# A change to a kernel

A Trainium2 kernel in Tile for eight cores. Each change is traced through the code before it is run; then its result is given, and at the end why.

## The inputs

From the reference program:

~~~python
D_MODEL = 1024
BATCH = 1
SEQ = 256
DEPTH = 2
HEAD_DIM = 64
H_SB = 4
H_DSA = 4
H_IDX = 4
D_IDX = 64
TOPK_MAX = 256
H_SW = 8
KV_SW = 2
WINDOW = 128
BLOCK = 128
N_BRANCH = 3
N_BUCKETS = 32
MAX_DISTANCE = 128
N_MEM = 256
H_X = 4
XHEAD_DIM = 128
D_FF_DENSE = (11 * D_MODEL) // 4
N_EXPERTS = 8
TOP_K_EXPERTS = 2
D_FF_EXPERT = (7 * D_MODEL) // 2
N_DENSE_LAYERS = (DEPTH + 1) // 2
N_MOE_LAYERS = DEPTH // 2
EPS = 1e-6
IN_SIZES = (
    H_SB * HEAD_DIM, H_SB * HEAD_DIM, H_SB * HEAD_DIM,
    H_DSA * HEAD_DIM, HEAD_DIM, HEAD_DIM,
    H_IDX * D_IDX, D_IDX, H_IDX,
    H_SW * HEAD_DIM, KV_SW * HEAD_DIM, KV_SW * HEAD_DIM,
    N_BRANCH * D_MODEL,
)
N_IN = sum(IN_SIZES)
kernel_name = 'hybrid_gated_sb_dsa_swa_moe'
_drawn_inputs = setup_float32
def setup_float32(seed: int = 0) -> dict:
    key = jax.random.key(0)
    ks = iter(jax.random.split(key, 32))
    D = D_MODEL
    def nrm(shape, scale):
        return jax.random.normal(next(ks), shape, jnp.float32) * scale
    def gain(shape):
        return 1.0 + nrm(shape, 0.02)
    w_a = H_SB * HEAD_DIM
    w_b = H_DSA * HEAD_DIM
    w_c = H_SW * HEAD_DIM
    w_x = H_X * XHEAD_DIM
    return {
        'x': nrm((BATCH, SEQ, D), 1.0),
        'mem': nrm((BATCH, N_MEM, D), 1.0),
        'rel_bias': nrm((N_BUCKETS, H_DSA + H_SW), 0.2),
        'norm_mix': gain((DEPTH, D)),
        'w_in': nrm((DEPTH, D, N_IN), D ** -0.5),
        'b_gate': nrm((DEPTH, N_BRANCH, D), 0.02),
        'qn_dsa': gain((DEPTH, HEAD_DIM)),
        'kn_dsa': gain((DEPTH, HEAD_DIM)),
        'qn_swa': gain((DEPTH, HEAD_DIM)),
        'kn_swa': gain((DEPTH, HEAD_DIM)),
        'sinks': nrm((DEPTH, H_SW), 0.5),
        'w_pa': nrm((DEPTH, w_a, D), w_a ** -0.5),
        'w_pb': nrm((DEPTH, w_b, D), w_b ** -0.5),
        'w_pc': nrm((DEPTH, w_c, D), w_c ** -0.5),
        'w_out': nrm((DEPTH, D, D), D ** -0.5),
        'norm_x': gain((DEPTH, D)),
        'norm_mem': gain((DEPTH, D)),
        'w_xq': nrm((DEPTH, D, w_x), D ** -0.5),
        'w_xkv': nrm((DEPTH, D, 2 * w_x), D ** -0.5),
        'w_xo': nrm((DEPTH, w_x, D), w_x ** -0.5),
        'qn_x': gain((DEPTH, XHEAD_DIM)),
        'kn_x': gain((DEPTH, XHEAD_DIM)),
        'norm_ffn': gain((DEPTH, D)),
        'w_gu_dense': nrm((N_DENSE_LAYERS, D, 2 * D_FF_DENSE), D ** -0.5),
        'w_down_dense': nrm((N_DENSE_LAYERS, D_FF_DENSE, D), D_FF_DENSE ** -0.5),
        'w_router': nrm((N_MOE_LAYERS, D, N_EXPERTS), D ** -0.5),
        'w_gu_moe': nrm((N_MOE_LAYERS, N_EXPERTS, D, 2 * D_FF_EXPERT), D ** -0.5),
        'w_down_moe': nrm((N_MOE_LAYERS, N_EXPERTS, D_FF_EXPERT, D), D_FF_EXPERT ** -0.5),
    }
def setup_float32(seed=0):
    import zlib
    import numpy as np
    out = dict(_drawn_inputs(seed))
    spreads = {}
    factors = {'b_gate': 2.764,
     'qn_dsa': 3.494,
     'kn_dsa': 2.748,
     'qn_swa': 8.0,
     'kn_swa': 8.0,
     'sinks': 16.479,
     'norm_x': 2.776,
     'qn_x': 3.154,
     'kn_x': 8.0}
    for name, (base, spread) in spreads.items():
        noise = np.random.default_rng([zlib.crc32(name.encode()), seed]).standard_normal(out[name].shape)
        drawn = base * np.exp(spread * noise) if base else spread * noise
        out[name] = __import__('jax').numpy.asarray(drawn.astype(out[name].dtype))
    for name, factor in factors.items():
        out[name] = (out[name] * factor).astype(out[name].dtype)
    return out
def setup_inputs():
    return {k: jnp.asarray(v).astype(jnp.bfloat16) for k, v in setup_float32(0).items()}
~~~

## The kernel

This version passes the check below. Parts that the changes do not touch are left out, as marked.

~~~python
import numpy as np
import ml_dtypes
import concourse.bass as bass
from concourse import mybir
F32 = mybir.dt.float32
BF = mybir.dt.bfloat16
ACT = mybir.ActivationFunctionType
ALU = mybir.AluOpType
AX = mybir.AxisListType.X
ds = bass.ds
NEG = -1.0e30
EPS = 1e-6
NSLOT = 25
MOE_A, MOE_B, MOE_C = 8, 11, 22
WARM_A, WARM_B, WARM_C, WARM_D, WARM_E = 3, 8, 6, 5, 3
FILL0, FILL1 = 3, 4
CAP = 48
GROUPS = [list(range(8))]
def input_shard_spec():
    a8 = ("core_a", "core_b", "hbm")
    return {
        "x": (None, a8, None),
# ... lines 23 to 32 left out
def _bucket(n):
    n = np.maximum(n, 0)
    nf = np.maximum(n, 1).astype(np.float32)
    large = 16 + (np.log(nf / np.float32(16)) / np.float32(np.log(8.0)) * np.float32(16)).astype(np.int32)
    return np.where(n < 16, n, np.minimum(large, 31))
# ... lines 38 to 65 left out
def kernel(tc, ins, outs):
    nc = tc.nc
    V, S, G, T, SP = nc.vector, nc.scalar, nc.gpsimd, nc.tensor, nc.sync
# ... lines 69 to 78 left out
    scr1 = nc.dram_tensor("scr1", [70400], BF)
    scr2 = nc.dram_tensor("scr2", [50176], BF)
    from contextlib import ExitStack
    st = ExitStack()
    with st:
# ... lines 84 to 87 left out
        pp = st.enter_context(tc.psum_pool(name="pp", bufs=8))
# ... lines 89 to 97 left out
        class _Wk:
            def tile(self, shape, dt, name):
                return wk_.tile(shape, dt, name=name, tag=share.get(name, name))
        wk = _Wk()
        def ps(shape, dt=F32):
            return pp.tile(shape, dt, name="ps", tag="ps")
        rowsn = cp.tile([16, 128], BF, name="rowsn")
        S.dma_start(out=rowsn[:], in_=ins["norm_mix"][:, :].rearrange("l (k p) -> (l k) p", p=128))
        xo = wk.tile([32, 1024], BF, name="kvb")
        SP.dma_start(out=xo[:], in_=ins["x"][0, :, :])
        identb = cp.tile([128, 128], BF, name="identb")
        SP.dma_start(out=identb[:], in_=identb_d[:, :])
        cfa = cp.tile([128, 512], F32, name="cfa")
        ONES = cp.tile([128, 128], F32, name="ones")
        V.memset(ONES[:], 1.0)
        ONES = ONES[:]
        NONES = cp.tile([128, 128], F32, name="nones")
        V.memset(NONES[:], -1.0)
        NONES = NONES[:]
        IDENT, BD, SMAT, NTRI = [cfa[:, 128 * i : 128 * i + 128] for i in range(4)]
        oht = cp.tile([33, 2, 512], BF, name="oht")
        S.dma_start(out=oht[:], in_=oh_d[:, :, :])
        rb = cp.tile([33, 5], BF, name="rb")
# ... lines 121 to 124 left out
        rows = cp.tile([64, 128], BF, name="rows")
# ... lines 126 to 136 left out
        def load(out, in_):
            i = SP.dma_start(out=out, in_=in_)
            if hold:
                tc.add_manual_dep(i.ins, hold[0].ins.name, mybir.DependencyInfo(mybir.DependencyClass.Sync, mybir.DependencyReason.DATA), reason="after the first exchange is ready")
        def slot(shape, name):
            return wp.tile(shape, BF, name=name, tag="ring", bufs=NSLOT)
# ... lines 143 to 160 left out
        def load_M(l):
            t = slot([128, 16, 128], "wM%d" % l)
            for hl in range(2):
                for n, o, m in (("w_pa", 0, 4), ("w_pc", 4, 8), ("w_pb", 12, 4)):
                    load(out=t[64 * hl : 64 * hl + 64, o : o + m], in_=ins[n][l].rearrange("(h d) n -> d h n", d=64))
            return t
        def load_rows(src, name, kt, n, per):
            r = []
            v = src.rearrange("(k p) n -> p k n", p=128)
            for i in range(0, kt, per):
                t = slot([128, per, n], "%s_%d" % (name, i))
                load(out=t[:], in_=v[:, i : i + per, :])
                r += [t[:, j, :] for j in range(per)]
            return r
        def moe_gu(i, q):
            t = slot([128, 8, 256], "mgu%d_%d" % (i, q))
            load(out=t[:], in_=ins["w_gu_moe"][0, 0].rearrange("(k p) n -> p k n", p=128)[:, :, 3584 * q + 256 * i : 3584 * q + 256 * i + 256])
            return t
        def moe_dn(i):
            q, j = divmod(i, 7)
            t = slot([128, 4, 512], "mdn%d" % i)
            src = ins["w_down_moe"][0, 0, 512 * j : 512 * j + 512, 512 * q : 512 * q + 512]
            load(out=t[:], in_=src.rearrange("(k p) n -> p k n", p=128))
            return t
        def moe_slot(i):
            return moe_gu(i // 2, i % 2) if i < 28 else moe_dn(i - 28)
        NGU = 28
        wA0 = load_A(0, (0, 1))
        dcm = cp.tile([128, 256], BF, name="dcm")
        load(out=dcm[:], in_=dcaus_d[:, ds(224 - 32 * pid, 256)])
        sbmask = cp.tile([128, 2, 128], BF, name="sbmask")
        for kt in range(2):
            load(out=sbmask[:, kt, :], in_=sbm_d[:, ds(128 + 128 * blk - 128 * kt, 128)])
        snk = cp.tile([128, 2], BF, name="snk")
        load(out=snk[:], in_=ins["sinks"][:, :].rearrange("l o -> o l").to_broadcast([128, 2]))
        st.enter_context(tc.manual_schedule(engines={mybir.EngineType.PE, mybir.EngineType.DVE, mybir.EngineType.Activation, mybir.EngineType.Pool}))
        epsT = cp.tile([128, 1], F32, name="epsT")
# ... lines 198 to 200 left out
        colsn = cp.tile([128, 16], F32, name="colsn")
        V.tensor_copy(colsn[:], gpn[:])
        cols = cp.tile([128, 64], F32, name="cols")
        nbg = cp.tile([128, 6], F32, name="nbg")
        qg = cp.tile([128, 8], F32, name="qg")
        snkf = cp.tile([128, 2], F32, name="snkf")
        def build_gains():
            gps = ps([128, 64], BF)
            T.transpose(gps[:], rows[:], identb[0:64, 0:64])
            V.tensor_copy(cols[:], gps[:])
            V.tensor_scalar(nbg[:], cols[:, 48:54], -1.0, None, ALU.mult)
            V.tensor_scalar(qg[:, 0:2], cols[:, 54:56], float(128.0 ** -0.5), None, ALU.mult)
            V.tensor_mul(qg[:, 6:8], qg[:, 0:2], cols[:, 56:58])
            V.tensor_scalar(qg[0:64, 2:4], cols[0:64, 62:64], 0.125, None, ALU.mult)
            V.tensor_scalar(qg[0:64, 4:6], cols[0:64, 60:62], 0.125, None, ALU.mult)
            V.tensor_copy(qg[64:128, 4:6], cols[64:128, 60:62])
        def gcol(which, l):
            if which == 0:
                return colsn[:, 8 * l : 8 * l + 8]
            return cols[:, 16 * which - 16 + 8 * l : 16 * which - 16 + 8 * l + 8]
        def rsqrt_to(out, src, n):
            np_ = out.shape[0]
            sp = out.start_partition() if hasattr(out, "start_partition") else 0
            S.activation(out, src, ACT.Ln, bias=epsT[sp : sp + np_, :], scale=1.0 / n)
            S.activation(out, out, ACT.Exp, scale=-0.5)
        class Norm:
            def __init__(self, g):
                self.g = g
                self.s1 = wk.tile([128, 2, 32], F32, name="n_s1")
                self.t1 = wk.tile([128, 8, 32], F32, name="n_t1")
                self.sq = wk.tile([128, 8, 32], F32, name="n_sq")
            def half(self, q, x):
                k = slice(4 * q, 4 * q + 4)
                V.tensor_mul(self.sq[:, k, :], x[:, k, :], x[:, k, :])
                V.tensor_reduce(self.s1[:, q, :], self.sq[:, k, :].rearrange("p k t -> p t k"), AX, ALU.add)
                V.tensor_mul(self.t1[:, k, :], x[:, k, :], self.g[:, k].unsqueeze(2).to_broadcast([128, 4, 32]))
            def end(self, out, warm=0):
# ... lines 238 to 242 left out
                r = wk.tile([128, 32], F32, name="n_r")
                rsqrt_to(r[:], p[:], 1024)
                h = wk.tile([128, 8, 32], F32, name="n_h")
# ... lines 246 to 254 left out
        zero = cp.tile([128, 512], BF, name="zero")
        V.memset(zero[:], 0.0)
        def warmup(n):
            p = ps([128, 512])
            for _ in range(n):
                T.matmul(p[:], zero[:, 0:128], zero[:], start=True, stop=True)
        def gather(out, mine, pattern="R p f -> S p R f", rearrange=False):
            with tc.collective(replica_groups=GROUPS, shared_outs=[out], sems=1) as cc:
                (recv,) = cc.sems
                kw = {"rearrange": pattern} if rearrange else {"repeat": pattern}
                inc = cc.remote_dma_broadcast_einops(out, mine, remote_sem=recv, **kw)
                cc.wait_inc(recv, 16, acquire=[out])
        bias = []
        def bias_write():
            rbx = cp.tile([33, 2, 128], BF, name="rbx")
# ... lines 270 to 273 left out
            f1s = wk.tile([128, 512], BF, name="f1s")
# ... lines 275 to 277 left out
            f2s = wk.tile([128, 384], BF, name="f2s")
            S.copy(f2s[:], f2[:, 0:384])
            bias.extend([f1s, f2s])
        def bias_read():
# ... lines 282 to 286 left out
            bD = cp.tile([128, 256], BF, name="bD")
            bS = cp.tile([128, 256], BF, name="bS")
# ... lines 289 to 294 left out
        xT = w2.tile([128, 8, 32], F32, name="xT")
# ... lines 296 to 299 left out
        hm0 = wk.tile([128, 8, 2, 32], BF, name="hm")
# ... lines 301 to 307 left out
        memt = wk.tile([128, 1024], BF, name="memt")
        load(out=memt[:], in_=ins["mem"][0, :, :])
        def load_kv(l):
            t = slot([128, 8, 256], "wkv%d" % l)
            src = ins["w_xkv"][l].rearrange("(k p) n -> p k n", p=128)
            load(out=t[:, :, 0:128], in_=src[:, :, ds(128 * hq, 128)])
            load(out=t[:, :, 128:256], in_=src[:, :, ds(512 + 128 * hq, 128)])
            wkv.append(t)
# ... lines 316 to 323 left out
        iota = cp.tile([128, CAP], F32, name="iota")
        sob = cp.tile([128, 256], BF, name="sob")
        STRICT, ONESB = sob[:, 0:128], sob[:, 128:256]
        wrt = cp.tile([128, 8, 8], BF, name="wrt")
# ... lines 328 to 343 left out
        def load_A1():
            late["A"] += load_A(1, (3, 4, 5))
            late["M"] = load_M(1)
            late["B"] = [load_rows(ins["w_out"][1][0:256], "wout1a", 2, 1024, 2)]
        def load_B1():
            late["B"] += [
                load_rows(ins["w_xq"][1], "wxq1", 8, 512, 4),
                load_rows(ins["w_xo"][1], "wxo1", 4, 1024, 2),
            ]
            load(out=iota[:], in_=cf_d[:, 512 : 512 + CAP])
            load(out=sob[:], in_=so_d[:, :])
            load(out=wrt[:], in_=ins["w_router"][0].rearrange("(k p) e -> p k e", p=128))
            load_moe(0, MOE_A)
        def load_moe(a, b):
            late.setdefault("moe", []).extend(moe_slot(i) for i in range(a, b))
        def gate(ins_):
            hold[:] = [ins_]
        kvst = {}
        def kv_prep0():
            pm = ps([128, 8, 128], BF)
            for k in range(8):
                T.transpose(pm[:, k, :], memt[:, 128 * k : 128 * k + 128], identb[:])
            mT = wk.tile([128, 8, 128], BF, name="mT")
            S.copy(mT[:], pm[:])
            kvst["mT"] = mT
        def kv_sq0():
            junk = wk.tile([128, 1024], BF, name="mg")
            ssm = cp.tile([128, 1], F32, name="ssm")
            S.activation(junk[:], memt[:], ACT.Square, accum_out=ssm[:])
            rm = cp.tile([128, 1], F32, name="rm")
            rsqrt_to(rm[:], ssm[:], 1024)
            kvst["rm"] = rm
        def kv_prep(l, part):
            if part:
                mg, mhl = kvst[l]
                G.tensor_copy(mhl[:, :, 0, :], mg[:])
                G.tensor_sub(mhl[:, :, 1, :], mg[:], mhl[:, :, 0, :])
                kvst[l] = mhl
                return
            mg = wk.tile([128, 8, 128], F32, name="mg")
            G.tensor_mul(mg[:], kvst["mT"][:], gcol(2, l).unsqueeze(2).to_broadcast([128, 8, 128]))
            mhl = wk.tile([128, 8, 2, 128], BF, name="mhl")
            kvst[l] = (mg, mhl)
        def kv_mm(l):
            mhl = kvst[l]
            pkv = ps([128, 256])
            n = 0
            for k in range(8):
                for hl in range(2):
                    T.matmul(pkv[:], mhl[:, k, hl, :], wkv[l][:, k, :], start=(n == 0), stop=(n == 15))
                    n += 1
            kvst["p"] = pkv
        def kv_finish(l):
            pkv, rm = kvst["p"], kvst["rm"]
            mine = wk.tile([128, 256], F32, name="kvm")
            vhl = mine[:, 128:256].bitcast(BF)
            kj = wk.tile([128, 128], F32, name="kv_k")
            kss = wk.tile([128, 1], F32, name="kv_ss")
# ... lines 402 to 409 left out
            full = cp.tile([128, 8, 256], F32, name="kv", tag="kv")
            return full, mine
        kvs = []
        def attn_layer(l, xT, hm, gnext, wA, wM, get_wB, after_AG, after_E2, after_E1):
# ... lines 414 to 418 left out
            mkv = wk.tile([128, 2, 32], F32, name="mkv")
# ... lines 420 to 424 left out
            hA = wk.tile([128, 8, 8, 2, 32], BF, name="hA")
            kvb = wk.tile([128, 8, 2, 32], F32, name="kvb")
# ... lines 427 to 435 left out
            qs = wk.tile([128, 4, 32], F32, name="qs")
            qi = qs[64:128].rearrange("p h t -> p (h t)")
            qb = qs[0:64].rearrange("p h t -> p (h t)")
            def q_proj(parts):
                pq = ps([128, 4, 2, 32])
                for lo, j in parts:
                    for h in range(4):
                        for k in range(8):
                            T.matmul(pq[lo : lo + 64, h], wA[j][:, k, 64 * h : 64 * h + 64], hm[:, k], start=(k == 0), stop=(k == 7))
                r = slice(parts[-1][0], parts[0][0] + 64)
                return lambda: V.tensor_reduce(qs[r], pq[r].rearrange("p h l t -> p h t l"), AX, ALU.add)
# ... lines 447 to 458 left out
            wid = wk.tile([128, 1], F32, name="wid")
            V.tensor_copy(wid[:], pw[:])
            fillq = []
            def proj(w, c0, m=128):
                box = {}
                def mk(k, hl):
                    def go():
                        if "p" not in box:
                            box["p"] = ps([128, 256])
                        T.matmul(box["p"][0:m, :], w[:, k, c0 : c0 + m], hA[:, :, k, hl, :], start=(k == 0 and hl == 0), stop=(k == 7 and hl == 1))
                    return go
                fillq.extend(mk(k, hl) for k in range(8) for hl in range(2))
                return box
            def fill(n):
                for _ in range(min(n, len(fillq))):
                    fillq.pop(0)()
# ... lines 475 to 477 left out
            def qb_norm():
                sqb2 = wk.tile([64, 128], F32, name="sqb2")
                S.activation(sqb2[:], qb, ACT.Square)
                pss2 = ps([64, 128])
                T.matmul(pss2[:], BD[0:64, 0:64], sqb2[:], start=True, stop=True)
                rqb = wk.tile([64, 128], F32, name="rqb")
                rsqrt_to(rqb[:], pss2[:], 64)
                qbn = wk.tile([64, 128], F32, name="qbn")
                V.scalar_tensor_tensor(qbn[:], qb, qg[0:64, 2 + l : 3 + l], rqb[:], ALU.mult, ALU.mult)
                return qbn
# ... lines 488 to 494 left out
            sqb = wk.tile([64, 256], F32, name="sqb")
            kb = kvb[0:64, :, 1, :]
            S.activation(sqb[:].rearrange("p (r t) -> p r t", t=32), kb, ACT.Square)
            sc = wk.tile([128, 256], F32, name="sc")
            V.tensor_scalar(sc[:], pidx[:], 0.0, wid[:], ALU.max, ALU.mult)
            kbg = wk.tile([64, 256], F32, name="kbg")
# ... lines 501 to 505 left out
            m8 = wk.tile([128, 8], F32, name="m8")
            wrk = wk.tile([128, 256], F32, name="wrk")
            def topk(n0, n1):
                for it in range(n0, n1):
                    src_ = psc if it == 0 else wrk
                    V.max(m8[:], src_[:])
                    V.match_replace(wrk[:], m8[:], src_[:], -3.0e38)
# ... lines 513 to 519 left out
            r2b = wk.tile([64, 256], F32, name="r2b")
            rsqrt_to(r2b[:], pss[:], 64)
            kbn = wk.tile([64, 256], F32, name="kbn")
            G.tensor_mul(kbn[:], kbg[:], r2b[:])
            sq3 = wk.tile([128, 256], F32, name="s_sq")
            S.activation(sq3[:], p2[:], ACT.Square)
            p2g = wk.tile([128, 256], F32, name="p2g")
            S.activation(p2g[:], p2[:], ACT.Copy, scale=qg[:, 4 + l : 5 + l])
            vT = wk.tile([128, 2, 256], F32, name="vT")
# ... lines 529 to 532 left out
            r3 = wk.tile([128, 256], F32, name="s_r")
            rsqrt_to(r3[:], pss3[:], 64)
            qn = wk.tile([64, 256], F32, name="qn")
            kn = wk.tile([64, 256], F32, name="kn")
# ... lines 537 to 540 left out
            qa = wk.tile([64, 128], F32, name="qa")
            ka = wk.tile([64, 256], F32, name="ka")
# ... lines 543 to 554 left out
            madd = wk.tile([128, 256], F32, name="madd")
# ... lines 556 to 561 left out
            def sb_scores(last):
                z = ps([128, 2, 128])
                T.matmul(z[:].rearrange("p a b -> p (a b)"), identb[:], sbmask[:].rearrange("p a b -> p (a b)"), start=True, stop=False)
                for kt in range(2):
                    T.matmul(z[:, kt, :], ka[:, 128 * kt : 128 * kt + 128], qa[:], start=False, stop=(last and kt == 1))
                return z
# ... lines 568 to 577 left out
            mx = wk.tile([128, 2], F32, name="mx")
            V.reduce_max(mx[:, 0:1], pW[:, 0:128], AX)
            V.reduce_max(mx[:, 1:2], pW[:, 128:384], AX)
            nm = wk.tile([128, 2], F32, name="nm")
            V.tensor_scalar(nm[:], mx[:], snkf[:, l : l + 1], -1.0, ALU.max, ALU.mult)
            sd = wk.tile([128, 256], F32, name="sd")
            V.tensor_add(sd[:], pS[:], madd[:])
            dm = wk.tile([128, 1], F32, name="dm")
            V.reduce_max(dm[:], sd[:], AX, negate=True)
            e1 = wk.tile([128, 2, 128], F32, name="e1")
# ... lines 588 to 590 left out
            sw = wk.tile([128, 384], F32, name="sw")
            es = wk.tile([128, 2], F32, name="es")
            sm = wk.tile([128, 2], F32, name="sm")
# ... lines 594 to 596 left out
            dsm = wk.tile([128, 1], F32, name="dsm")
            S.activation(sd[:], sd[:], ACT.Exp, bias=dm[:], accum_out=dsm[:])
            spl = wk.tile([128, 2, 128], F32, name="spl")
            V.scalar_tensor_tensor(spl[:], pz[:], 0.0, e1[:], ALU.max, ALU.add)
            vt = wk.tile([128, 2, 192], F32, name="vt")
# ... lines 602 to 613 left out
            att = wk.tile([128, 2, 128], F32, name="att")
# ... lines 615 to 622 left out
            swT = wk.tile([128, 384], F32, name="swT")
# ... lines 624 to 627 left out
            sdT = wk.tile([128, 256], F32, name="sdT")
            V.tensor_copy(sdT[:], pT2[:])
            om = wk.tile([128, 512], BF, name="om")
            def hilo(c0, c1, src_):
                S.copy(om[0:64, c0:c1], src_)
                return V.tensor_sub(om[64:128, c0:c1], src_, om[0:64, c0:c1])
# ... lines 634 to 649 left out
            oA = wk.tile([128, 8, 384], BF, name="oA")
            oB = wk.tile([128, 8, 128], BF, name="oB")
# ... lines 652 to 660 left out
            gt = wk.tile([128, 3, 256], F32, name="gt")
            for br, b in zip((0, 2, 1), gb):
                fill(max(0, len(fillq) - {0: 32, 2: 16, 1: 0}[br]))
                g_ = gt[:, br, :]
                S.activation(g_, b["p"][:], ACT.Exp, bias=nbg[:, 3 * l + br : 3 * l + br + 1], scale=-1.0)
# ... lines 666 to 677 left out
            mg = wk.tile([128, 256], F32, name="m_a")
            mb = wk.tile([128, 256], F32, name="m_b")
            mc = wk.tile([128, 256], F32, name="m_c")
# ... lines 681 to 684 left out
            mm = wk.tile([128, 8, 2, 32], BF, name="mm")
# ... lines 686 to 691 left out
            mA = wk.tile([128, 8, 2, 32], BF, name="mA")
            mAo, mmi = mA[:].rearrange("p s h t -> p s (h t)"), mm[:].rearrange("p s h t -> p s (h t)")
            if l == 0:
                kv_mm(0)
                kvs.append(kv_finish(0))
                kvo = kvs[0][0][:]
                with tc.collective(replica_groups=GROUPS, shared_outs=[mAo, kvo], sems=2) as cc:
                    cc.remote_dma_broadcast_einops(mAo, mmi, remote_sem=cc.sems[0], rearrange="R p S f -> S p R f")
                    cc.remote_dma_broadcast_einops(kvo, kvs[0][1][:], remote_sem=cc.sems[1], repeat="R p f -> S p R f")
                    cc.wait_inc(cc.sems[0], 16, acquire=[mAo])
                    cc.wait_inc(cc.sems[1], 16, acquire=[kvo])
            else:
                gather(mAo, mmi, "R p S f -> S p R f", True)
                warmup(WARM_B)
# ... lines 706 to 708 left out
            def addproj(x, w, rhs, nk, post):
                y = w2.tile([128, 8, 32], F32, name="xT")
                for q in range(2):
# ... lines 712 to 721 left out
                    post(q, y)
                return y
            t1 = wk.tile([128, 8, 32], F32, name="n_t1")
            xn = wk.tile([128, 8, 2, 32], BF, name="xn")
            def post1(q, y):
                k = slice(4 * q, 4 * q + 4)
                V.tensor_mul(t1[:, k, :], y[:, k, :], gcol(1, l)[:, k].unsqueeze(2).to_broadcast([128, 4, 32]))
                S.copy(xn[:, k, 0, :], t1[:, k, :])
                V.tensor_sub(xn[:, k, 1, :], t1[:, k, :], xn[:, k, 0, :])
# ... lines 731 to 735 left out
            sqx_ = wk.tile([128, 8, 32], F32, name="n_sq")
            V.tensor_mul(sqx_[:], x1[:], x1[:])
            s1 = wk.tile([128, 32], F32, name="n_s1")
            V.tensor_reduce(s1[:], sqx_[:].rearrange("p k t -> p t k"), AX, ALU.add)
            pqx = ps([128, 4, 2, 32])
            for h in range(4):
# ... lines 742 to 744 left out
            qx = wk.tile([128, 4, 32], F32, name="qx")
            V.tensor_reduce(qx[:], pqx[:].rearrange("p h l t -> p h t l"), AX, ALU.add)
            sqx = wk.tile([128, 128], F32, name="x_sq")
            qxf = qx[:].rearrange("p h t -> p (h t)")
# ... lines 749 to 752 left out
            xe = wk.tile([128, 1], F32, name="xe")
            V.tensor_scalar(xe[:], pn[:], EPS / 1024.0, EPS * EPS, ALU.mult, ALU.add)
            pSx = ps([128, 256])
            for h in range(4):
# ... lines 757 to 759 left out
            xm = wk.tile([128, 1], F32, name="xm")
            V.reduce_max(xm[:], pSx[:], AX)
            xc = wk.tile([128, 1], F32, name="xc")
            S.activation(xc[:], psx[:], ACT.Ln, bias=xe[:], scale=1.0 / 128)
            S.activation(xc[:], xc[:], ACT.Exp, scale=-0.5)
            V.tensor_scalar(xm[:], xm[:], xc[:], -1.0, ALU.mult, ALU.mult)
            xsm = wk.tile([128, 1], F32, name="xsm")
            pe = wk.tile([128, 256], F32, name="pe")
            S.activation(pe[:], pSx[:], ACT.Exp, bias=xm[:], scale=xc[:], accum_out=xsm[:])
            V.reciprocal(xsm[:], xsm[:])
            ph = wk.tile([128, 2, 256], BF, name="ph")
            S.activation(ph[:, 0, :], pe[:], ACT.Copy, scale=xsm[:])
            V.scalar_tensor_tensor(ph[:, 1, :], pe[:], xsm[:], ph[:, 0, :], ALU.mult, ALU.subtract)
            pTx = ps([128, 2, 2, 128], BF)
            for hl in range(2):
                for j in range(2):
                    T.transpose(pTx[:, hl, j, :], ph[:, hl, 128 * j : 128 * j + 128], identb[:])
            phT = wk.tile([128, 2, 2, 128], BF, name="phT")
            S.copy(phT[:], pTx[:])
# ... lines 779 to 786 left out
            oxl = wk.tile([128, 4, 2, 32], BF, name="oxl")
# ... lines 788 to 791 left out
            if l == 0:
                hn = wk.tile([128, 8, 2, 32], BF, name="hm")
            else:
                hnt = wk.tile([128, 2, 8, 32], BF, name="hm")
                hn = hnt[:].rearrange("p h k t -> p k h t")
            nrm.end(hn)
            return x2, hn
        x2, hf = attn_layer(0, xT, hm0, gcol(3, 0), wA0, wM0, lambda: wB0, None, load_ffn, lambda: wB0.append(load_rows(ins["w_xo"][0], "wxo0", 4, 1024, 2)))
        hF = wk.tile([128, 8, 8, 2, 32], BF, name="hA")
# ... lines 801 to 804 left out
        ahl = wk.tile([128, 3, 2, 256], BF, name="ahl")
        for i, (o, n_) in enumerate(fts):
# ... lines 807 to 818 left out
            eg = wk.tile([128, 256], F32, name="eg")
# ... lines 820 to 826 left out
        yS = [wk.tile([128, 8, 4, 32], F32, name="yS%d" % q) for q in range(2)]
        yR = [wk.tile([128, 8, 4, 32], F32, name="yR%d" % q) for q in range(2)]
        for d in range(8):
            p = ps([128, 256])
            n = 0
            for i, (o, n_) in enumerate(fts):
                for hl in range(2):
                    T.matmul(p[:], wdn[i][0:n_, 128 * d : 128 * d + 128], ahl[0:n_, i, hl, :], start=(n == 0), stop=(n == 5))
                    n += 1
            (S.copy if d % 2 else V.tensor_copy)(yS[d // 4][:, :, d % 4, :], p[:].rearrange("p (s t) -> p s t", t=32))
        with tc.collective(replica_groups=GROUPS, shared_outs=[yR[0][:], yR[1][:]], sems=2) as cc:
            dst = [y[:].rearrange("p s d t -> p s (d t)") for y in yR]
            for q in range(2):
# ... lines 840 to 843 left out
        x3 = w2.tile([128, 8, 32], F32, name="xT")
        nrm = Norm(gcol(0, 1))
        for q in range(2):
            k = slice(4 * q, 4 * q + 4)
            i_ = V.tensor_reduce(x3[:, k, :], yR[q][:].rearrange("p r d t -> p d t r"), AX, ALU.add)
            if q == 0:
                gate(i_)
# ... lines 851 to 853 left out
        hm1 = wk.tile([128, 8, 2, 32], BF, name="hm")
# ... lines 855 to 863 left out
        t8 = wk.tile([32, 8], F32, name="t8")
        V.max(t8[:], plg[:])
        rep = wk.tile([32, 8], F32, name="rep")
        V.memset(rep[:], 3.0e38)
        V.tensor_copy(rep[:, 0:2], t8[:, 0:2])
        nm1 = wk.tile([32, 1], F32, name="nm1")
        V.tensor_scalar(nm1[:], t8[:, 0:1], -1.0, None, ALU.mult)
        mr = wk.tile([32, 8], F32, name="mr")
        V.match_replace(mr[:], rep[:], plg[:], -3.0e38)
        eg2 = wk.tile([32, 8], F32, name="eg2")
        S.activation(eg2[:], plg[:], ACT.Exp, bias=nm1[:])
        esum = wk.tile([32, 1], F32, name="esum")
        V.scalar_tensor_tensor(eg2[:], mr[:], -2.0e38, eg2[:], ALU.is_lt, ALU.mult, accum_out=esum[:])
        V.reciprocal(esum[:], esum[:])
        gte = wk.tile([32, 8], F32, name="gte")
        gate(V.tensor_scalar(gte[:], eg2[:], esum[:], None, ALU.mult))
        load_moe(MOE_C, 42)
        hfA = wk.tile([128, 8, 8, 32], BF, name="hA")
        gA = wk.tile([128, 2, 8], F32, name="gA")
        hfo = hfA[:].rearrange("p r k t -> p r (k t)")
        ybf = wk.tile([128, 2, 1024], BF, name="ybf")
        G.memset(ybf[:], 0.0)
        with tc.collective(replica_groups=GROUPS, shared_outs=[hfo, gA[:]], sems=2) as cc:
            cc.remote_dma_broadcast_einops(hfo, hf[:, :, 0, :], remote_sem=cc.sems[0], repeat="R p k t -> S p R (k t)")
            cc.remote_dma_broadcast_einops(gA[:], gte[:], remote_sem=cc.sems[1], repeat="R (a t) f -> S (R t) a f", sizes={"a": 2})
            cc.wait_inc(cc.sems[0], 16, acquire=[hfo])
            cc.wait_inc(cc.sems[1], 16, acquire=[gA[:]])
        tok = wk.tile([128, 2, 1024], BF, name="tok")
        hT = [wk.tile([128, 8, 128], BF, name="hT%d" % a) for a in range(2)]
        for a in range(2):
            V.tensor_copy(hT[a][:].rearrange("p k (r t) -> p k r t", t=16), hfA[:, :, :, 16 * a : 16 * a + 16].rearrange("p r k t -> p k r t"))
        gown = gA[:, :, ds(pid, 1)].rearrange("p a o -> p (a o)")
        msk = wk.tile([128, 2], BF, name="msk")
        V.tensor_scalar(msk[:], gown, 0.0, None, ALU.is_gt)
        ptk = []
        for a in range(2):
            for q in range(2):
                ptk.append(ps([128, 4, 128], BF))
                for k in range(4):
                    T.transpose(ptk[-1][:, k, :], hT[a][:, 4 * q + k, :], identb[:])
                if len(ptk) == 2:
                    ppos = ps([128, 2])
                    T.matmul(ppos[:, 0:1], STRICT, msk[:, 0:1], start=True, stop=True)
                    T.matmul(ppos[:, 1:2], STRICT, msk[:, 1:2], start=True, stop=False)
                    T.matmul(ppos[:, 1:2], ONESB, msk[:, 0:1], start=False, stop=True)
        pos = wk.tile([128, 2], F32, name="pos")
        V.scalar_tensor_tensor(pos[:], msk[:], -1000.0, ppos[:], ALU.mult, ALU.add)
        ghl = wk.tile([128, 2, 2], BF, name="ghl")
        def select(name, at):
            sel = wk.tile([128, 2, CAP], BF, name=name)
            for b in range(2):
                V.tensor_scalar(sel[:, b, :], iota[:], at[:, b : b + 1], None, ALU.is_equal)
            return sel
        def gather_slots(sel, name):
            hs = wk.tile([128, 8, CAP], BF, name=name)
            for q in range(2):
                p = ps([128, 4, CAP])
                for k in range(4):
                    for b in range(2):
                        T.matmul(p[:, k, :], tok[:, b, 128 * (4 * q + k) : 128 * (4 * q + k) + 128], sel[:, b, :], start=(b == 0), stop=(b == 1))
                (V.tensor_copy if q else S.copy)(hs[:, 4 * q : 4 * q + 4, :], p[:])
            return hs
        def slot_gates(sel, sfx):
            pgs = ps([128, 2])
            for b in range(2):
                T.matmul(pgs[0:CAP, :], sel[:, b, :], ghl[:, b, :], start=(b == 0), stop=(b == 1))
            gs = wk.tile([128, 1], F32, name="gs" + sfx)
            V.tensor_reduce(gs[0:CAP], pgs[0:CAP], AX, ALU.add)
            pst = ps([128, 2, 128], BF)
            for b in range(2):
                T.transpose(pst[0:CAP, b, :], sel[:, b, :], identb[:])
            selT = wk.tile([128, 2, 128], BF, name="selT" + sfx)
            V.tensor_copy(selT[0:CAP], pst[0:CAP])
            return gs, selT
        def ffn_up(hs, w, c0, out):
            pgu_ = ps([128, 2, CAP])
            for q in range(2):
                for k in range(8):
                    T.matmul(pgu_[:, q, :], w[q][:, k, c0 : c0 + 128], hs[:, k, :], start=(k == 0), stop=(k == 7))
            e = w2.tile([128, CAP], F32, name="me", bufs=3)
            S.activation(e[:], pgu_[:, 0, :], ACT.Exp, scale=-1.0)
            S.activation(e[:], e[:], ACT.Ln, bias=1.0)
            S.activation(e[:], e[:], ACT.Exp, scale=-1.0)
            V.tensor_mul(e[:], pgu_[:, 0, :], e[:])
            V.tensor_mul(out, e[:], pgu_[:, 1, :])
        selb = select("selb", pos)
        for i in range(4):
            (V.tensor_copy if i == 3 else S.copy)(tok[:, i // 2, 512 * (i % 2) : 512 * (i % 2) + 512], ptk[i][:].rearrange("p k d -> p (k d)"))
        V.tensor_copy(ghl[:, :, 0], gown)
        V.tensor_sub(ghl[:, :, 1], gown, ghl[:, :, 0])
        hs = gather_slots(selb, "hs")
        aT = wk.tile([128, 28, CAP], BF, name="aT")
        x2t = wk.tile([64, 2, 256], F32, name="x2t")
        cnti = wk.tile([128, 1], mybir.dt.int32, name="cnti")
        for i in range(28):
            ffn_up(hs, late["moe"][i // 2 * 2 : i // 2 * 2 + 2], 128 * (i % 2), aT[:, i, :])
            if i == 0:
                gs, selT = slot_gates(selb, "")
                cntp = ps([128, 1])
                T.matmul(cntp[:], ONESB, msk[:, 0:1], start=True, stop=False)
                T.matmul(cntp[:], ONESB, msk[:, 1:2], start=False, stop=True)
                V.tensor_copy(cnti[:], cntp[:])
            if i == 2:
# ... lines 967 to 972 left out
        at2 = wk.tile([128, 2], F32, name="posb")
        cnt = nc.values_load(cnti[0:1, 0:1], min_val=0, max_val=256)
        with tc.If(cnt > CAP):
            V.tensor_copy(at2[:], pos[:])
            with tc.For_i(0, 2, 1):
                V.tensor_scalar(at2[:], at2[:], float(-CAP), None, ALU.add)
                sel = select("selb2", at2)
                hs2 = gather_slots(sel, "hs")
                gs2, selT2 = slot_gates(sel, "2")
                py = [ps([128, 512]), ps([128, 512])]
                for p in py:
                    T.matmul(p[:], zero[:, 0:128], zero[:], start=True, stop=False)
                with tc.For_i(0, 28, 2) as i0:
                    xw = wk.tile([128, 2, 2, 8, 128], BF, name="xw")
                    xd = wk.tile([128, 2, 1024], BF, name="xd")
                    xa = wk.tile([128, 2, CAP], BF, name="xa")
                    for j in range(2):
                        for q in range(2):
                            SP.dma_start(out=xw[:, j, q], in_=ins["w_gu_moe"][0, 0, :, ds(i0 * 128 + (3584 * q + 128 * j), 128)].rearrange("(k p) n -> p k n", p=128))
                        SP.dma_start(out=xd[:, j], in_=ins["w_down_moe"][0, 0, ds(i0 * 128 + 128 * j, 128), :])
                        ffn_up(hs2, (xw[:, j, 0], xw[:, j, 1]), 0, xa[:, j, :])
                        for q in range(2):
                            T.matmul(py[q][0:CAP, :], xa[:, j, :], xd[:, j, 512 * q : 512 * q + 512], start=False, stop=False)
                for p in py:
                    T.matmul(p[:], zero[:, 0:128], zero[:], start=False, stop=True)
                yb2 = wk.tile([128, 1024], BF, name="yb2")
                for q in range(2):
                    V.tensor_scalar(yb2[0:CAP, 512 * q : 512 * q + 512], py[q][0:CAP, :], gs2[0:CAP, :], None, ALU.mult)
                for b in range(2):
                    for q in range(2):
                        p = ps([128, 512])
                        T.matmul(p[:], selT2[0:CAP, b, :], yb2[0:CAP, 512 * q : 512 * q + 512], start=True, stop=True)
                        yv = ybf[:, b, 512 * q : 512 * q + 512]
                        V.tensor_add(yv, yv, p[:])
        yq = [wk.tile([128, 2, 2, 256], BF, name="yq%d" % q) for q in range(2)]
        yts, psc_ = [], []
        def evacuate(q, pd):
            yt = wk.tile([128, 4, CAP], BF, name="yt%d" % q)
            S.copy(yt[:, 0:2, :], pd[0][:])
            V.tensor_copy(yt[:, 2:4, :], pd[1][:])
            yts.append(yt)
        def scatter_begin(q):
            yb = wk.tile([128, 512], BF, name="yb%d" % q)
            pt = [ps([128, 2, 128], BF), ps([128, 2, 128], BF)]
            for d in range(4):
                T.transpose(pt[d // 2][0:CAP, d % 2, :], yts[q][:, d, :], identb[:])
            S.activation(yb[0:CAP, 0:256], pt[0][0:CAP].rearrange("p d t -> p (d t)"), ACT.Copy, scale=gs[0:CAP, :])
            V.tensor_scalar(yb[0:CAP, 256:512], pt[1][0:CAP].rearrange("p d t -> p (d t)"), gs[0:CAP, :], None, ALU.mult)
            for b in range(2):
                p = ps([128, 512])
                T.matmul(p[:], identb[:], ybf[:, b, 512 * q : 512 * q + 512], start=True, stop=False)
                psc_.append(p)
            return yb
        def scatter_end(q, yb):
            for b in range(2):
                p = psc_[2 * q + b]
                T.matmul(p[:], selT[0:CAP, b, :], yb[0:CAP, :], start=False, stop=True)
                (S.copy if b else V.tensor_copy)(yq[q][:, :, b, :], p[:].rearrange("p (c f) -> p c f", f=256))
        for q in range(2):
            pd = [ps([128, 2, CAP]), ps([128, 2, CAP])]
            for p in pd:
                T.matmul(p[:].rearrange("p d t -> p (d t)"), zero[:, 0:128], zero[:, 0 : 2 * CAP], start=True, stop=False)
            for j in range(7):
                w = late["moe"][28 + 7 * q + j]
                for kk in range(4):
                    for d in range(4):
                        T.matmul(pd[d // 2][:, d % 2, :], w[:, kk, 128 * d : 128 * d + 128], aT[:, 4 * j + kk, :], start=False, stop=(j == 6 and kk == 3 and d % 2 == 1))
                if q == 1 and j == 0:
                    yb0 = scatter_begin(0)
                if q == 1 and j == 1:
                    scatter_end(0, yb0)
            evacuate(q, pd)
        scatter_end(1, scatter_begin(1))
        yT = [wk.tile([64, 8, 256], BF, name="yT%d" % q) for q in range(2)]
        with tc.collective(replica_groups=GROUPS, shared_outs=[t[:] for t in yT], sems=2) as cc:
            for q in range(2):
                cc.remote_dma_broadcast_einops(
# ... lines 1050 to 1055 left out
        for q in range(2):
# ... lines 1057 to 1059 left out
            for r in range(8):
                T.matmul(p[:], identb[0:64, 0:64], yT[q][:, r, :], start=(r == 0), stop=(r == 7))
            fin.append(wk.tile([64, 256], BF, name="fin%d" % q))
            V.tensor_add(fin[q][:], p[:], x2t[:, q, :])
            finA.append(wk.tile([64, 8, 256], BF, name="finA%d" % q))
        with tc.collective(replica_groups=GROUPS, shared_outs=[t[:] for t in finA], sems=2) as cc:
            for q in range(2):
                cc.remote_dma_broadcast_einops(finA[q][:], fin[q][:], remote_sem=cc.sems[q], repeat="R p f -> S p R f")
# ... lines 1068 to 1070 left out
        for q in range(2):
            for c in range(2):
                (SP if c else S).dma_start(out=ov[q, c], in_=finA[q][32 * c : 32 * c + 32])
~~~

## The check

Each version is built for the chip and then run in the instruction-level simulator with its race detector on. The run must end, and the outputs must be finite and agree with the reference within bounds. A version can fail by a data race, a semaphore race, a deadlock, NaN or inf, wrong values, a read of memory that it has not written, or a refusal by the build. The simulator fills memory that was never written with NaN and refuses most reads of bytes that still belong to an earlier tile. Tile gives a tile its slot at its first write; tiles of one tag take their slots in the order in which the code first writes them, while other ready work may be reordered; a deadlock over slots is found when the kernel is built.

## Change 1, to the kernel above

~~~diff
--- before.py
+++ after.py
@@ -970,40 +970,49 @@
                         for k in range(2):
                             T.matmul(p[32 * c : 32 * c + 32, 128 * k : 128 * k + 128], x2[:, 4 * q + 2 * c + k, :], IDENT, start=True, stop=True, tile_position=(0, 32 * c))
                     V.tensor_copy(x2t[:, q, :], p[:])
+        def down_acc():
+            pd = [ps([128, 2, CAP]), ps([128, 2, CAP])]
+            for p in pd:
+                T.matmul(p[:].rearrange("p d t -> p (d t)"), zero[:, 0:128], zero[:, 0 : 2 * CAP], start=True, stop=False)
+            return pd
+        pd0 = down_acc()
         at2 = wk.tile([128, 2], F32, name="posb")
         cnt = nc.values_load(cnti[0:1, 0:1], min_val=0, max_val=256)
+        def extra_pass(src):
+            V.tensor_scalar(at2[:], src, float(-CAP), None, ALU.add)
+            sel = select("selb2", at2)
+            hs2 = gather_slots(sel, "hs")
+            gs2, selT2 = slot_gates(sel, "2")
+            py = [ps([128, 512]), ps([128, 512])]
+            for p in py:
+                T.matmul(p[:], zero[:, 0:128], zero[:], start=True, stop=False)
+            with tc.For_i(0, 14, 1) as i0:
+                xw = wk.tile([128, 2, 8, 256], BF, name="xw")
+                xd = wk.tile([128, 2, 1024], BF, name="xd")
+                xa = wk.tile([128, 2, CAP], BF, name="xa")
+                for q in range(2):
+                    SP.dma_start(out=xw[:, q], in_=ins["w_gu_moe"][0, 0, :, ds(i0 * 256 + 3584 * q, 256)].rearrange("(k p) n -> p k n", p=128))
+                SP.dma_start(out=xd[:], in_=ins["w_down_moe"][0, 0, ds(i0 * 256, 256), :].rearrange("(k p) n -> p k n", p=128))
+                for j in range(2):
+                    ffn_up(hs2, (xw[:, 0], xw[:, 1]), 128 * j, xa[:, j, :])
+                for j in range(2):
+                    for q in range(2):
+                        T.matmul(py[q][0:CAP, :], xa[:, j, :], xd[:, j, 512 * q : 512 * q + 512], start=False, stop=False)
+            for p in py:
+                T.matmul(p[:], zero[:, 0:128], zero[:], start=False, stop=True)
+            yb2 = wk.tile([128, 1024], BF, name="yb2")
+            for q in range(2):
+                V.tensor_scalar(yb2[0:CAP, 512 * q : 512 * q + 512], py[q][0:CAP, :], gs2[0:CAP, :], None, ALU.mult)
+            for b in range(2):
+                for q in range(2):
+                    p = ps([128, 512])
+                    T.matmul(p[:], selT2[0:CAP, b, :], yb2[0:CAP, 512 * q : 512 * q + 512], start=True, stop=True)
+                    yv = ybf[:, b, 512 * q : 512 * q + 512]
+                    V.tensor_add(yv, yv, p[:])
         with tc.If(cnt > CAP):
-            V.tensor_copy(at2[:], pos[:])
-            with tc.For_i(0, 2, 1):
-                V.tensor_scalar(at2[:], at2[:], float(-CAP), None, ALU.add)
-                sel = select("selb2", at2)
-                hs2 = gather_slots(sel, "hs")
-                gs2, selT2 = slot_gates(sel, "2")
-                py = [ps([128, 512]), ps([128, 512])]
-                for p in py:
-                    T.matmul(p[:], zero[:, 0:128], zero[:], start=True, stop=False)
-                with tc.For_i(0, 28, 2) as i0:
-                    xw = wk.tile([128, 2, 2, 8, 128], BF, name="xw")
-                    xd = wk.tile([128, 2, 1024], BF, name="xd")
-                    xa = wk.tile([128, 2, CAP], BF, name="xa")
-                    for j in range(2):
-                        for q in range(2):
-                            SP.dma_start(out=xw[:, j, q], in_=ins["w_gu_moe"][0, 0, :, ds(i0 * 128 + (3584 * q + 128 * j), 128)].rearrange("(k p) n -> p k n", p=128))
-                        SP.dma_start(out=xd[:, j], in_=ins["w_down_moe"][0, 0, ds(i0 * 128 + 128 * j, 128), :])
-                        ffn_up(hs2, (xw[:, j, 0], xw[:, j, 1]), 0, xa[:, j, :])
-                        for q in range(2):
-                            T.matmul(py[q][0:CAP, :], xa[:, j, :], xd[:, j, 512 * q : 512 * q + 512], start=False, stop=False)
-                for p in py:
-                    T.matmul(p[:], zero[:, 0:128], zero[:], start=False, stop=True)
-                yb2 = wk.tile([128, 1024], BF, name="yb2")
-                for q in range(2):
-                    V.tensor_scalar(yb2[0:CAP, 512 * q : 512 * q + 512], py[q][0:CAP, :], gs2[0:CAP, :], None, ALU.mult)
-                for b in range(2):
-                    for q in range(2):
-                        p = ps([128, 512])
-                        T.matmul(p[:], selT2[0:CAP, b, :], yb2[0:CAP, 512 * q : 512 * q + 512], start=True, stop=True)
-                        yv = ybf[:, b, 512 * q : 512 * q + 512]
-                        V.tensor_add(yv, yv, p[:])
+            extra_pass(pos[:])
+            with tc.If(cnt > 2 * CAP):
+                extra_pass(at2[:])
         yq = [wk.tile([128, 2, 2, 256], BF, name="yq%d" % q) for q in range(2)]
         yts, psc_ = [], []
         def evacuate(q, pd):
@@ -1029,9 +1038,7 @@
                 T.matmul(p[:], selT[0:CAP, b, :], yb[0:CAP, :], start=False, stop=True)
                 (S.copy if b else V.tensor_copy)(yq[q][:, :, b, :], p[:].rearrange("p (c f) -> p c f", f=256))
         for q in range(2):
-            pd = [ps([128, 2, CAP]), ps([128, 2, CAP])]
-            for p in pd:
-                T.matmul(p[:].rearrange("p d t -> p (d t)"), zero[:, 0:128], zero[:, 0 : 2 * CAP], start=True, stop=False)
+            pd = down_acc() if q else pd0
             for j in range(7):
                 w = late["moe"][28 + 7 * q + j]
                 for kk in range(4):
~~~

### Trace

1. The diff, hunk by hunk.
 - New `down_acc()` makes two `ps([128, 2, CAP])` tiles and runs a zero matmul with `start=True, stop=False` over columns 0 to 95 of each. `pd0 = down_acc()` is called before `values_load`, so two banks of tag "ps" (`bufs=8`) are held across the `If`.
 - New `extra_pass(src)` is the old body of `For_i(0, 2, 1)`. `at2` is written from `src` instead of from a copy of `pos`.
 - The weight loop becomes `For_i(0, 14, 1)`. `xw` becomes `[128, 2, 8, 256]`, its DMAs drop from four to two, and one DMA fills `xd`. The two `ffn_up` calls now precede the four down matmuls.
 - The `If` body becomes `extra_pass(pos[:])`, then a nested `If(cnt > 2 * CAP)` with `extra_pass(at2[:])`.
 - In the last loop, q=0 uses `pd0` and q=1 calls `down_acc()`.

2. Slot positions. Previously `at2` was a copy of `pos`; trip 0 gave `pos - 48` and trip 1 gave `pos - 96`. Now the first pass writes `at2 = pos - 48` and the second `at2 = at2 - 48 = pos - 96`. `src` equals the output in the second pass only, an elementwise `[128, 2]` fp32 operation with identical input and output. The count bounds a Vector 2-port hazard to partial overlap, and exact overlap is none. `pos` is written by the `scalar_tensor_tensor` ahead of `selb`. If cnt is at most 48, `at2` is neither written nor read. This matches trip for trip.

3. Does the nested test drop tokens? A token with rank r falls in pass 0 for r of 0 to 47, pass 1 for 48 to 95, and pass 2 for 96 to 143. With cnt = 64, ranks 48 to 63 are in pass 1, and no rank reaches 96, so the skipped pass would have had an all-zero `sel`. With cnt = 96 the last rank is 95 and `96 > 96` is false, which is right. With cnt = 97 rank 96 exists and the branch runs. Unselected tokens have `pos` near -1000 and never equal `iota`. Above 144 tokens both versions drop the same ranks. `cnt` comes from `cnti`, the sum of `msk` over both halves by the two `ONESB` matmuls, and is loaded once before the outer `If`.

4. Weight indices. `xw[:, q]` receives `ds(i0 * 256 + 3584 * q, 256)`.
 - Trip 0: columns 0 to 255 and 3584 to 3839. Trip 7: 1792 to 2047 and 5376 to 5631. Trip 13: 3328 to 3583 and 6912 to 7167. The width is 7168, so the last trip ends exactly at the bound.
 - The destination is `[128, 8, 256]`, the source `(k p) n -> p k n` with 1024 rows is `[128, 8, 256]`, equal shapes.
 - Old `i0` ran 0, 2 to 26, times 128, the same 256-column blocks.

5. `ffn_up(hs2, (xw[:, 0], xw[:, 1]), 128 * j, ...)` reads `w[q][:, k, c0 : c0 + 128]`. For j=1 that is columns 128 to 255 of the block, which the old `xw[:, 1, q]` held at `3584 * q + 128 * j`. Index 0 is the gate half and index 1 the up half, as `pgu_[:, 0]` and `pgu_[:, 1]` expect. Each stationary operand is `[128, 128]` bf16 and the moving one `[128, 48]`. Legal, and the column order agrees.

6. `xd` takes rows `256 * i0` to `256 * i0 + 255` as `(k p) n -> p k n`, so `xd[p, k]` holds row `256 * i0 + 128 * k + p`. Unit j of `xa` is hidden rows `256 * i0 + 128 * j + p`, and the down matmul contracts `xa[:, j]` with `xd[:, j]`: the same row. At trip 13 the last row is 3583. The split acts on a slice of static length 256 whose offset alone is dynamic. The SBUF side keeps partitions in dim 0, as the Trainium skill requires of a DMA. The largest descriptor count is 128 x 8 runs for one `xw` half, far under 65,535 per engine.

7. Space. `xw` was 2 x 2 x 8 x 128 = 4096 elements and is 2 x 8 x 256 = 4096. `xd` and `xa` keep their shapes. SBUF does not grow.

8. Do tiles of the two passes collide? `selb2`, `hs`, `gs2`, `selT2`, `xw`, `xd`, `xa`, `yb2` are requested twice in code order. The last reader of each first-pass tile (`gs2` in the `yb2` scaling, `selT2` and `yb2` in the final four matmuls) precedes the nested `If`, so each release precedes the second request. The main `hs` is last read by `ffn_up` at i=27, before the `If`. `gs` and `selT` of the main pass use other names ("gs" with no suffix, "selT") and stay intact for `scatter_begin` and `scatter_end`.

9. PSUM slots: can holding `pd0` starve the body? Live before `pd0`: `ptk` was copied into `tok`, `ppos` read into `pos`, `cntp` into `cnti`, and `pgu_` of i=27 ends with its last multiply. Inside a pass: `pd0` 2; the gather tiles, `pgs` and `pst` come and go; then `py` 2. That leaves 4 of 8 for `pgu_` (one per `ffn_up`, two per trip) and the four `p` of the scatter. After the last scatter matmul `py` is already released. A cycle would need a request whose predecessor waits on `pd0`'s release, after the `If`. Tile allocates slots from a free pool, so four other slots serve. Peak need is `pd0` 2 + `py` 2 + a few, at most 8. No cycle is visible.

10. Does `pd0` keep zeros and its bits across the `If`? The Trainium skill says a `start` matmul clears bits only over its own bank and written quadrants, and that the bits persist. Both `pd0` tiles own a bank each until `evacuate(0)`, so no `py` or `pgu_` start can touch them. The 128 x 96 zero matmul sets bits on all four quadrants and on columns 0 to 95. The later `start=False` matmuls with d=0..3 add onto zeros. The final `stop` at d odd closes each bank. The early writes are on the same TensorE queue as the later adds, and the skill states matmuls complete in program order.

11. `py`: zero start before the loop, 14 trips x 2 x 2 adds onto partitions 0 to 47, zero stop after it. `py` rows 0 to 47 over columns 0 to 511 were all covered by the start. The regrouping of `ffn_up` before the down matmuls changes no summation order per bank: j=0 then j=1 for each q. `xa[:, j, :]` is written by Vector and read by TensorE under Tile's own semaphores.

12. `ybf`: `G.memset` writes all of it before the gather collective. Each pass reads and adds in place on Vector, second after first. `scatter_begin` reads it after the `If` by TensorE. Whether the pass ran or not, the bytes are written.

13. The q loop. q=0 takes `pd0`; q=1 takes two new banks, then `pt` 2 and `psc_` 2, while `pd0` frees after its evacuation: at most 8 at once, as that loop always needed. No collective sits inside either `If`, so cores may branch differently.

14. Weighing. Indices, shapes, ranks and bits all check out. The riskiest new access is the accumulation into `pd0` across a conditional region; `pd = down_acc() if q else pd0` keeps the banks live and the zero `start=True` matmul covers every column later added to. The remaining doubt is the builder's handling of a loop inside nested conditionals, which printed lines do not show failing. The forecast is a pass.

Verdict before the run: it passes the check (chance of passing: 83 in 100).

### Result

The version deadlocked.

~~~text
concourse.bass_interp.DeadlockException: Deadlock detected!
Tile ps_3019 (needed by I-3013, BassTileConditionalBlock from kernel.py::1012) is waiting for a slot of tag 'ps' (without tag= or offset=, a tile's tag is its name) of pool 'pp' (bufs=8); only 2 of that tag's slots are held (by ps_2994, ps_2995), but this control-flow block can't start until as many are free as its body uses.
If the tiles on a line above must be live at the same time, raise bufs= for their tag or give some of them another tag.
Core 0, ins I-3265, InstMatmult from kernel.py::1046 deadlocked waiting for instruction I-3013, BassTileConditionalBlock from kernel.py::1012 to start in instruction I-3265
Core 0, ins I-3266, InstMatmult from kernel.py::1046 deadlocked waiting for instruction I-3265, InstMatmult from kernel.py::1046 to start in instruction I-3266
Core 0, ins I-3267, InstMatmult from kernel.py::1046 deadlocked waiting for instruction I-3266, InstMatmult from kernel.py::1046 to start in instruction I-3267
Core 0, ins I-3271, InstMatmult from kernel.py::1046 deadlocked waiting for instruction I-3267, I
~~~

## Trying a fix

`kernel.py::1012`, counted through the hunk, is the outer `with tc.If(cnt > CAP):`. As block `I-3013` it waits for `ps_3019`, while `ps_2994` and `ps_2995` hold two slots of tag `ps`: the pair of `pd0 = down_acc()`. Their readers, the matmuls at 1046, stand after the block and wait for it. Six of eight slots stay free, so the body's reservation, whose figure is not printed, exceeds six; one pass requests 2 gather tiles, `pgs`, `pst`, 2 `py`, 2 `pgu_` and 4 scatter tiles. Step 9 counted live tiles instead of this up-front reservation. The message is cut after `I-3267`. No `ps` tile may be held across the outer `If`. A separate tag would take banks from the eight used elsewhere, so the call moves below it. The inner `For_i` holds only `py` against two `pgu_`.

~~~diff
--- before.py
+++ after.py
@@ -976,5 +976,4 @@
                 T.matmul(p[:].rearrange("p d t -> p (d t)"), zero[:, 0:128], zero[:, 0 : 2 * CAP], start=True, stop=False)
             return pd
-        pd0 = down_acc()
         at2 = wk.tile([128, 2], F32, name="posb")
         cnt = nc.values_load(cnti[0:1, 0:1], min_val=0, max_val=256)
@@ -1014,4 +1013,5 @@
             with tc.If(cnt > 2 * CAP):
                 extra_pass(at2[:])
+        pd0 = down_acc()
         yq = [wk.tile([128, 2, 2, 256], BF, name="yq%d" % q) for q in range(2)]
         yts, psc_ = [], []
~~~

With `pd0` first written after the outer `If`, none of its two slots is held when the block reserves, and the zero matmuls still precede every q=0 accumulation. The first pass reads all its `ps` tiles before the nested `If`, so that block can find its slots too. The remaining risk is a reservation for the nested `If` that counts tiles of both passes, which the first deadlock would have hidden. A pass is likely. Chance of passing: 88 in 100.

The patched version passed the check.

The patched version passed, so moving `pd0` cures the fault for the check; it was not run on a chip. Two wordings need correction. The matmuls at 1046 are not "Their readers": they write `pd0`, and the copies in `evacuate` read it. "No `ps` tile may be held" is too strong: a body using at most six slots, cut inside `extra_pass`, would let `pd0` stay. The patch gives up opening `pd0` before the `If`.

## Why change 1 failed

The deciding rule comes from the message: a control-flow block "can't start until as many are free as its body uses" of a tag's slots. The exact charge for this body is not printed, but it is seven or eight: with two slots held the six free ones were too few, and the patched version passed with `bufs=8`. Before the change `pd` was allocated after the block, so this pair was not held when the block had to start.

On a chip. The build stops while the instructions are being ordered, so no program exists and nothing reaches a chip.

The trace in hindsight. Step 9 went wrong. It wrote "Peak need is `pd0` 2 + `py` 2 + a few, at most 8" and "four other slots serve", counting live tiles as though each request inside the block could take a slot when it was reached. It never asked what the block as a whole must have free before it starts, though an `If` is scheduled as a discrete unit. Its sentence on a request "whose predecessor waits on `pd0`'s release" described the cycle, then dismissed it as not visible.

The printed code showed the risk: a pair is live across the `If`, `bufs=8` is fixed, and one pass requests more tiles of the tag than that. That the block needs its slots free before it starts is stated only by the message, but the move of a live pair across the block called for the question. The patched version changes only that placement, and it passed.

Step 14 placed its remaining doubt on a loop inside nested conditionals and did not name the slots; the patched version keeps that nesting. Step 2's sentence about a "count" bounding a 2-port hazard is muddled, though exact in-place use is harmless there. Step 3 has the mask the wrong way round: `V.scalar_tensor_tensor(pos[:], msk[:], -1000.0, ppos[:], ALU.mult, ALU.add)` puts the tokens with `msk` 1, the selected ones, near -1000 and leaves the others at their count in `ppos`. The values of `iota` are not printed; the slip does not bear on the deadlock.

To carry over. When a change keeps tiles of a tag live across a Tile `If` whose body does not use them, add the slots they hold to the slots the whole block body uses of that tag, nested blocks included (possibly all `bufs` of them when it requests that many tiles or more), and compare with `bufs`; peak liveness inside the body is not a safe measure.
